# A change to a kernel

A Trainium2 kernel in Tile. Each change is traced through the code before it is run; then its result is given, and at the end why.

## The inputs

From the reference program:

~~~python
D_MODEL = 1024
BATCH = 1
SEQ = 2048
DEPTH = 1
GLA_HEADS = 4
GLA_VAL_WIDTH = D_MODEL // 2
GLA_DV = GLA_VAL_WIDTH // GLA_HEADS
GLA_DK = GLA_DV // 2
GLA_KEY_WIDTH = GLA_HEADS * GLA_DK
GLA_GATE_RANK = 16
GLA_TAU = 16.0
GLA_CHUNK = 64
ATT_WIDTH = D_MODEL - GLA_VAL_WIDTH
ATT_HEAD_DIM = 64
ATT_HEADS = ATT_WIDTH // ATT_HEAD_DIM
ROT_DIM = ATT_HEAD_DIM // 4
ROPE_THETA = 500000.0
DILATED_PATTERNS = ((128, 1), (512, 4), (2048, 16))
MIX_WIDTH = GLA_VAL_WIDTH + ATT_WIDTH
IN_WIDTH = 2 * GLA_KEY_WIDTH + 2 * GLA_VAL_WIDTH + 2 * GLA_GATE_RANK + 3 * ATT_WIDTH
MOE_GROUPS = 4
MOE_EXPERTS_PER_GROUP = 8
MOE_N_EXPERTS = MOE_GROUPS * MOE_EXPERTS_PER_GROUP
MOE_TOP_K = 2
MOE_D_FF = D_MODEL // 2
MOE_BLOCK = 128
EPS = 1e-6
NEG_INF = -1e30
kernel_name = 'hybrid_gla_dilated_attn_hier_moe'
_drawn_inputs = setup_inputs
def setup_inputs(seed: int = 0) -> dict:
    key = jax.random.key(seed)
    ks = jax.random.split(key, 18)
    def nrm(k, shape, scale):
        return jax.random.normal(k, shape, jnp.float32) * scale
    return {
        'x': nrm(ks[0], (BATCH, SEQ, D_MODEL), 1.0),
        'norm1_w': 1.0 + nrm(ks[1], (DEPTH, D_MODEL), 0.02),
        'w_in': nrm(ks[2], (DEPTH, D_MODEL, IN_WIDTH), D_MODEL ** -0.5),
        'gla_fwd_gate_w': nrm(ks[3], (DEPTH, GLA_GATE_RANK, GLA_KEY_WIDTH), GLA_GATE_RANK ** -0.5),
        'gla_fwd_gate_b': nrm(ks[4], (DEPTH, GLA_KEY_WIDTH), 0.1),
        'gla_bwd_gate_w': nrm(ks[5], (DEPTH, GLA_GATE_RANK, GLA_KEY_WIDTH), GLA_GATE_RANK ** -0.5),
        'gla_bwd_gate_b': nrm(ks[6], (DEPTH, GLA_KEY_WIDTH), 0.1),
        'gla_norm_w': 1.0 + nrm(ks[7], (DEPTH, GLA_DV), 0.02),
        'w_out': nrm(ks[8], (DEPTH, MIX_WIDTH, D_MODEL), MIX_WIDTH ** -0.5),
        'norm2_w': 1.0 + nrm(ks[9], (DEPTH, D_MODEL), 0.02),
        'router_group_w': nrm(ks[10], (DEPTH, D_MODEL, MOE_GROUPS), D_MODEL ** -0.5),
        'router_group_b': nrm(ks[11], (DEPTH, MOE_GROUPS), 0.01),
        'router_expert_w': nrm(ks[12], (DEPTH, MOE_GROUPS, D_MODEL, MOE_EXPERTS_PER_GROUP), D_MODEL ** -0.5),
        'router_expert_b': nrm(ks[13], (DEPTH, MOE_GROUPS, MOE_EXPERTS_PER_GROUP), 0.01),
        'expert_w_gate': nrm(ks[14], (DEPTH, MOE_N_EXPERTS, D_MODEL, MOE_D_FF), D_MODEL ** -0.5),
        'expert_w_up': nrm(ks[15], (DEPTH, MOE_N_EXPERTS, D_MODEL, MOE_D_FF), D_MODEL ** -0.5),
        'expert_w_down': nrm(ks[16], (DEPTH, MOE_N_EXPERTS, MOE_D_FF, D_MODEL), MOE_D_FF ** -0.5),
        'final_norm_w': 1.0 + nrm(ks[17], (D_MODEL,), 0.02),
    }
def setup_inputs(seed=0):
    import zlib
    import numpy as np
    out = dict(_drawn_inputs(seed))
    spreads = {}
    factors = {'router_group_b': 4.781, 'router_expert_b': 3.526, 'final_norm_w': 2.877}
    for name, (base, spread) in spreads.items():
        noise = np.random.default_rng([zlib.crc32(name.encode()), seed]).standard_normal(out[name].shape)
        drawn = base * np.exp(spread * noise) if base else spread * noise
        out[name] = __import__('jax').numpy.asarray(drawn.astype(out[name].dtype))
    for name, factor in factors.items():
        out[name] = (out[name] * factor).astype(out[name].dtype)
    return out
~~~

## The kernel

This version passes the check below. Parts that the changes do not touch are left out, as marked.

~~~python
import math
from contextlib import ExitStack
from itertools import zip_longest
import numpy as np
import concourse.bass as bass
import concourse.tile as tile
from concourse import mybir
from concourse.bass import ds
from concourse.masks import make_identity
from concourse._compat import with_exitstack
F32 = mybir.dt.float32
F32R = mybir.dt.float32r
# ... lines 13 to 19 left out
PSUM = bass.MemoryType.PSUM
DRAM = bass.MemoryType.DRAM
P = 128
S = 2048
D = 1024
KD = D // P
NQ = 4
TQ = S // NQ
# ... lines 28 to 30 left out
NWIDE = 16
# ... lines 32 to 46 left out
MAN = {mybir.EngineType.PE, mybir.EngineType.Activation, mybir.EngineType.DVE}
FDVE = (1, 3, 6, 8, 11, 13, 15)
WRB = 3
PRE_AT = 8
EARLY = {1: 13, 2: 13, 3: 15}
# ... lines 52 to 58 stand in the diff
    return ap.bitcast(F32)
def host_constants():
    t = np.arange(S, dtype=np.float32)
    inv = np.float32(500000.0) ** (-(np.arange(0, 16, 2, dtype=np.float32) / np.float32(16)))
    ang = t[:, None] * inv.astype(np.float32)[None, :]
    cos, sin = np.cos(ang).T.astype(np.float32), np.sin(ang).T.astype(np.float32)
    one, zero = np.ones((48, S), np.float32), np.zeros((48, S), np.float32)
    ropec = np.tile(np.concatenate([cos, cos, one], 0), (2, 1))
# ... lines 67 to 70 left out
    amask = np.concatenate(mid + [band(np.arange(128), np.arange(128))], 1)
    import ml_dtypes
    return {"ropec": np.ascontiguousarray(ropec), "ropes": np.ascontiguousarray(ropes),
            "amask": amask.astype(ml_dtypes.bfloat16)}
@with_exitstack
def tile_trunk(ctx, tc, x, norm1_w, w_in, gfw, gfb, gbw, gbb, gnw, w_out, norm2_w, rgw, rgb, rew, reb,
               ewg, ewu, ewd, fnw, ropec, ropes, amask, out):
    nc = tc.nc
    V, A, G, T, SY = nc.vector, nc.scalar, nc.gpsimd, nc.tensor, nc.sync
    dr = ctx.enter_context(tc.tile_pool(name="dr", bufs=1, space=DRAM))
# ... lines 81 to 87 stand in the diff
    ggS = scratch("gg", (S, 512))
# ... lines 89 to 95 stand in the diff
    uS2 = scratch("u2", (S, D))
    xS = scratch("xlist", (2, NE))
    cp = ctx.enter_context(tc.tile_pool(name="cp", bufs=1, reuse_waits="tile"))
    ident = cp.tile([P, P], F32, name="ident")
    make_identity(nc, ident)
    mhalf = cp.tile([P, 16], F32, name="mhalf")
# ... lines 102 to 107 left out
    def load_twice(eng, dst, src):
        for e in range(2):
            eng.dma_start(dst[64 * e:64 * e + 64], src)
    ident_swap = [(i + 8) % 16 if i < 16 else i for i in range(32)]
    def split(dst_hi, dst_lo, src, low=None):
        A.copy(dst_hi, src)
        (low or V).tensor_tensor(dst_lo, src, f32(dst_hi), op=ALU.subtract)
    def w_stat(pm, u, w, m0, m, cuts=1):
        ps = pm.tile([P, 512], F32, name="psm")
        (uh, ul), (wh, wl) = u, w
        for c in range(cuts):
            ts = slice(512 // cuts * c, 512 // cuts * (c + 1))
# ... lines 120 to 124 left out
    def x_stat(pm, u, w, i, n):
        ps = pm.tile([P, 512], F32, name="psm")
        (uh, ul), (wh, wl) = u, w
        sl = slice(i * P, (i + 1) * P)
        for k in range(KD):
            T.matmul(ps[:, :n], uh[:, k, sl], wh[:, k, :n], start=(k == 0), stop=False)
# ... lines 131 to 138 stand in the diff
        if p == 2:
            return (lambda t: t[:, b::16]), (lambda t: duo(t, b)), am[:, 768:896], 0
        st, c, j, nj = (1, 0, b, 16) if p == 0 else (4, *divmod(b, 4), 4)
        k0 = min(max(P * j - 64, 0), P * nj - 256)
# ... lines 143 to 171 stand in the diff
        wr = ca.enter_context(tc.tile_pool(name="wr", bufs=WRB, reuse_waits="tile"))
        pm = ca.enter_context(tc.tile_pool(name="pm", bufs=4, space=PSUM, reuse_waits="tile"))
        pool_w = {}
        def load_w(pool, c0, n, low=None):
            wh = pool.tile([P, KD, pool_w[pool]], F32R, name="wh")[:, :, :n]
            wl = pool.tile([P, KD, pool_w[pool]], F32R, name="wl")[:, :, :n]
            for k in range(0, KD, 2):
                raw = wr.tile([P, 2, 288], F32, name="wraw")[:, :, :n]
                SY.dma_start(raw, winr[:, k:k + 2, c0:c0 + n])
                split(wh[:, k:k + 2], wl[:, k:k + 2], raw, low)
            return wh, wl
        with ExitStack() as c1:
            wa = c1.enter_context(tc.tile_pool(name="wa", bufs=4, reuse_waits="tile"))
            ev = c1.enter_context(tc.tile_pool(name="ev", bufs=2, reuse_waits="tile"))
            xp = c1.enter_context(tc.tile_pool(name="xp", bufs=2, reuse_waits="tile"))
            sm = c1.enter_context(tc.tile_pool(name="sm", bufs=4, reuse_waits="tile"))
            pt = c1.enter_context(tc.tile_pool(name="pt", bufs=2, space=PSUM, reuse_waits="tile"))
# ... lines 189 to 193 left out
            def norm_tile(q, i):
                if i == 0:
                    U[q] = [up[q % 2].tile([P, KD, TQ], F32R, name=n) for n in ("uhi", "ulo")]
                xt = XT.pop((q, i))
                xs = xp.tile([P, D], F32, name="xs")
                ss = sm.tile([P, 1], F32, name="ss")
                A.activation(xs, xt, AF.Square, accum_out=ss)
# ... lines 201 to 205 left out
            def turn_tile(q, i, xs):
                uhi, ulo = U[q]
                for hf in range(2):
                    ps = pt.tile([P, 4, P], F32, name="pst")
                    for j in range(4):
                        k = 4 * hf + j
                        T.transpose(ps[:, j, :], xs[:, k * P:(k + 1) * P], ident)
                    split(uhi[:, 4 * hf:4 * hf + 4, i * P:(i + 1) * P], ulo[:, 4 * hf:4 * hf + 4, i * P:(i + 1) * P], ps)
# ... lines 214 to 216 left out
            def att_pair(q, u, w, m, name, j, cs, sn):
                dh, dl = (qS[:, 64:128], qS[:, 0:64]) if name == "q" else (khS, klS)
# ... lines 219 to 224 left out
                V.tensor_tensor(ra, ps, cs, op=ALU.mult)
                G.tensor_tensor(rb, rb, sn, op=ALU.mult)
                V.tensor_tensor(ra, ra, rb, op=ALU.add)
                split(hi, lo, ra)
                for src, dst in ((f32(hi), dh), (f32(lo), dl)):
                    for e in range(2):
                        G.dma_start(dst[2 * j + e, :, q * TQ:(q + 1) * TQ], src[64 * e:64 * e + 64])
            def rope_load(q):
                ct = [ev.tile([P, 512], F32, name=n) for n in ("cs", "sn")]
                for t, src in zip(ct, (ropec, ropes)):
# ... lines 235 to 241 stand in the diff
                x_load(0, i)
            xs = norm_tile(0, 0)
            for i in range(4):
                if i == 0:
                    wq.append(load_w(wa, C_AQ, 256, G))
# ... lines 247 to 251 left out
            for q in range(NQ):
                cs, sn = rope_load(q)
                xs = None
                for n in range(8):
                    if len(wq) < 4 and n % 2 == 0:
                        wq.append(load_w(wa, (C_AQ, C_AQ, C_AK, C_AK)[n // 2 + 1] + 256 * ((n // 2 + 1) % 2), 256))
# ... lines 258 to 261 left out
                        else:
                            turn_tile(q + 1, n // 2, xs)
                    att_pair(q, U[q], wq[n // 2], n % 2, "qk"[n // 4], n % 4, cs, sn)
        cg = ctx.enter_context(ExitStack())
        gr = cg.enter_context(tc.tile_pool(name="gr", bufs=1, side="right", reuse_waits="tile"))
# ... lines 267 to 272 stand in the diff
            V.memset(raw, 0.0)
            for i in range(0, 96, 32):
                SY.dma_start(raw[i:i + 16, :, 0:64], gfw[0].rearrange("r (g d) -> r g d", g=4))
                SY.dma_start(raw[i + 16:i + 32, :, 64:128], gbw[0].rearrange("r (g d) -> r g d", g=4))
            A.copy(w2, raw)
            V.tensor_tensor(w2[32:64], raw[32:64], f32(w2[32:64]), op=ALU.subtract)
# ... lines 279 to 283 left out
        def quarters():
            return [slice(512 * c, 512 * c + 512) for c in range(4)]
        def gla_decay(g, pS):
            tab = gr.tile([P, 2 * S], F32, name="tab")
            ta, tb = tab[:, 0:S], tab[:, S:2 * S]
            for sl in quarters():
                lr = gr.tile([96, 512], F32R, name="lr", bufs=2)
                G.dma_start(lr, lrS[:, sl])
                ps = pS.tile([P, 512], F32, name="psg")
                T.matmul(ps, w2[:, g, :], lr, start=True, stop=True)
                A.activation(ta[:, sl], ps, AF.Abs, bias=gb[:, g:g + 1])
                V.tensor_scalar(tb[:, sl], ps, gb[:, g:g + 1], 0.0, op0=ALU.add, op1=ALU.min)
                yield
            for f, kw in ((AF.Exp, {"scale": -1.0}), (AF.Ln, {"bias": 1.0})):
                for hf in range(2):
                    hs = slice(1024 * hf, 1024 * hf + 1024)
                    A.activation(ta[:, hs], ta[:, hs], f, **kw)
                    if f == AF.Exp:
                        yield
            dec = gr.tile([P, 32], F32, name="dec", bufs=2)
            e3 = tb.rearrange("p (n t) -> p n t", t=64)
            blocks = lambda t: t.rearrange("p (n t) -> p n t", t=64)
            for sl in quarters():
                G.tensor_tensor(tb[:, sl], tb[:, sl], ta[:, sl], op=ALU.subtract)
                yield
                for r, o in ((slice(0, 64), slice(None)), (slice(64, 128), slice(None, None, -1))):
                    V.tensor_tensor_scan(ta[r, sl][:, o], rm[r, o], tb[r, sl][:, o], 0.0,
                                         op0=ALU.mult, op1=ALU.add)
                A.activation(tb[:, sl], ta[:, sl], AF.Exp, scale=1.0 / 16)
                A.activation(ta[:, sl], ta[:, sl], AF.Exp, scale=-1.0 / 16)
                yield
# ... lines 315 to 317 left out
        with ExitStack() as c2:
            wp = c2.enter_context(tc.tile_pool(name="wp", bufs=2, reuse_waits="tile"))
            ev = c2.enter_context(tc.tile_pool(name="ev2", bufs=2, reuse_waits="tile"))
            lp = c2.enter_context(tc.tile_pool(name="lp", bufs=1, reuse_waits="tile"))
# ... lines 322 to 325 left out
            def load_quarter(q):
                uhi, ulo = [up[1 - q].tile([P, KD, TQ], F32R, name=n) for n in ("uhi", "ulo")]
                for k in range(0, KD, 2):
                    for t, src in ((uhi, uS[0]), (ulo, uS[1])):
                        coming.append((t[:, k:k + 2].rearrange("p k t -> p (k t)"), src[q][:, k * TQ:(k + 2) * TQ]))
# ... lines 331 to 336 left out
            def low_rank(q, lt):
                ps = pg1.tile([P, 512], F32, name="psg")
                for i in range(4):
                    T.transpose(ps[0:32, P * i:P * i + P], lt[:, i], ident)
                hi, lo = [ev.tile([P, 512], F32, name="ef")[0:32] for _ in range(2)]
                A.copy(hi.bitcast(F32R), ps[0:32])
                V.tensor_tensor(lo, ps[0:32], hi, op=ALU.subtract)
                for i, t in enumerate((hi, hi, lo)):
                    G.dma_start(lrS[32 * i:32 * i + 32, q * TQ:(q + 1) * TQ], t)
            def tok_group(q, u, w, dst, d0, n):
                e = ev.tile([P, 4, 256], F32, name="et")
                if n > 256:
                    lt = ev.tile([P, 4, 32], F32, name="el", bufs=1)
                for i in range(4):
                    ps = x_stat(pm, u, w, i, n)
                    if n > 256:
                        V.tensor_copy(lt[:, i], ps[:, 256:n])
# ... lines 354 to 359 left out
                if dst is ggS:
                    A.activation(e, e, AF.Silu)
                    eb = e.rearrange("p i (g n) -> p (i g) n", n=P)
                    G.tensor_tensor(eb, eb, nw2[:, None, :].to_broadcast([P, 8, P]), op=ALU.mult)
                    pump(6)
                if n > 256:
                    low_rank(q, lt)
                t0 = q * TQ
                G.dma_start(dst[t0:t0 + TQ, d0:d0 + 256].rearrange("(i p) n -> p i n", p=P), e)
            pa = c2.enter_context(tc.tile_pool(name="pa", bufs=2, reuse_waits="tile"))
            sp = c2.enter_context(tc.tile_pool(name="sp", bufs=4, reuse_waits="tile"))
            pS = c2.enter_context(tc.tile_pool(name="pS", bufs=3, space=PSUM, reuse_waits="tile"))
            MX = {}
            KK = [pa.tile([P, 2, S], F32R, name=f"kk{i}", bufs=1) for i in range(2)]
            for t in KK:
                G.memset(f32(t)[0:64, 1], 0.0)
            def maxima_load(h):
                aq = pa.tile([P, S], F32R, name="aq")
                kk = KK[h % 2]
                G.dma_start(aq, qS[h, 0:128])
                load_twice(G, kk[:, 0], khS[h])
                G.dma_start(kk[64:128, 1], klS[h])
                MX[h] = aq, kk
            def maxima(h):
                aq, kk = MX.pop(h)
                for p in range(3):
                    for b0 in range(0, 16, 2):
                        if p == 0 and b0 == 4 and h < 7:
                            maxima_load(h + 1)
                        ps = pS.tile([P, 512], F32, name="psS")
                        for i in range(2):
                            qa, ka, _, _ = block(p, b0 + i)
                            o = ps[:, i * 256:i * 256 + 256]
                            if p == 2:
                                T.matmul(o, qa(aq), kk[:, :, b0 + i::16], start=True, stop=True)
                            else:
                                T.matmul(o, qa(aq), ka(kk[:, 0]), start=True, stop=False)
                                T.matmul(o, qa(aq), ka(kk[:, 1]), start=False, stop=True)
                        for i in range(2):
                            o, n = ps[:, i * 256:i * 256 + 256], P if p == 2 else 256
                            ma = block(p, b0 + i)[2]
                            st = sp.tile([P, 256], F32, name="st")
                            col = p * 128 + h * 16 + b0 + i
# ... lines 403 to 410 stand in the diff
                    yield from maxima(h)
            work1 = all_maxima()
            decay_constants()
            pg1 = c2.enter_context(tc.tile_pool(name="pg1", bufs=1, space=PSUM, reuse_waits="tile"))
            decay0 = gla_decay(0, pg1)
            def pump(n):
                for _ in range(n):
# ... lines 418 to 424 left out
            nxt = load_w(wp, *jobs[0][1:3])
            for n, (q, c0, nc_, dst, d0) in enumerate(jobs):
                w = nxt
                if nc_ > 256 and q in (3, 1):
                    U[q // 2] = load_quarter(q // 2)
# ... lines 430 to 436 stand in the diff
                    nxt = load_w(wp, *jobs[n + 1][1:3])
                if d0 is None:
                    for m in range(2):
                        feat_group(q, U[q], w, 128 * m, 128, dst, 128 * m)
                        pump(3)
                else:
                    tok_group(q, U[q], w, dst, d0, nc_)
                if q == 0 and nc_ == 256:
                    for _ in range(3):
                        next(decay0, None)
            for _ in decay0:
# ... lines 448 to 452 left out
    with ExitStack() as cb:
        vp = cb.enter_context(tc.tile_pool(name="vp", bufs=3, reuse_waits="tile"))
        pp = cb.enter_context(tc.tile_pool(name="pp", bufs=PPB, reuse_waits="tile"))
        gp = cb.enter_context(tc.tile_pool(name="gp", bufs=1, reuse_waits="tile"))
        gs = cb.enter_context(tc.tile_pool(name="gs", bufs=2, reuse_waits="tile"))
        psS = cb.enter_context(tc.tile_pool(name="psS", bufs=PSS, space=PSUM, reuse_waits="tile"))
        psO = cb.enter_context(tc.tile_pool(name="psO", bufs=PSO, space=PSUM, reuse_waits="tile"))
        psG = cb.enter_context(tc.tile_pool(name="psG", bufs=PSG, space=PSUM, reuse_waits="tile"))
        BB = [[pb[e].tile([P, S], F32R, name=n) for n in ("bq", "bk")] for e in range(2)]
# ... lines 462 to 473 stand in the diff
            vt = vp.tile([P, 16, 64], F32, name="vt")
            cols = slice(64 * h, 64 * h + 64)
            if p == 0:
                SY.dma_start(vt, vS[:, cols].rearrange("(b p) n -> p b n", p=P))
            elif p == 1:
# ... lines 479 to 483 left out
        def wout_load(k):
            raw = vp.tile([P, D], F32, name="vt")
            SY.dma_start(raw, w_out[0, k * P:(k + 1) * P, :])
            t = pb[k // 4].tile([P, 2, D], F32R, name=("aq", "ak", "bq", "bk")[k % 4])
            A.copy(t[:, 0], raw)
            (G if k < 4 else V).tensor_tensor(t[:, 1], raw, f32(t[:, 0]), op=ALU.subtract)
            WO.append(t)
# ... lines 491 to 498 stand in the diff
                    yield h, 0, (b, b + 8)
                for b in range(8):
                    yield h, 1, (b, b + 8)
                for c in (0, 4, 1, 5, 2, 6, 3, 7):
                    yield h, 2, (c, c + 8)
        def att_scores(h, p, blocks):
            if h not in ATT:
                ATT[h] = att_load(h)
            aq, ak, bq, bk = ATT[h]
            ps = psS.tile([P, 512], F32, name="psS")
            pt = pp.tile([P, 512], F32, name="pt")
            sv, pv = [t.rearrange("p (e n) -> p e n", n=256) for t in (ps, pt)]
            m = [block(p, b)[2] for b in blocks]
            n, o = (P, P * (blocks[0] % 2)) if p == 2 else (256, 0)
            mask = lambda e, k: m[e][:, None, :].to_broadcast([P, k, n])
            if p or blocks[0] not in (0, 7):
                ATT["last"] = T.matmul(sv[:, :, o:o + n], identb, mask(0, 2), start=True, stop=False, skip_group_check=True)
            else:
                for e in range(2):
                    ATT["last"] = T.matmul(sv[:, e:e + 1, o:o + n], identb, mask(e, 1), start=(e == 0), stop=False, skip_group_check=True)
            for e, b in enumerate(blocks):
                ks, qs, _, _ = block(p, b)
                T.matmul(sv[:, e], ks(ak), qs(aq), start=False, stop=False, skip_group_check=True)
                T.matmul(sv[:, e], ks(bk), qs(bq), start=False, stop=True, skip_group_check=True)
            if p < 2:
                z = 16 >> 2 * p
                A.activation(pv.rearrange("p e (z l) -> p e l z", z=z), sv.rearrange("p e (l z) -> p e l z", z=z), AF.Exp, scale=0.125)
            else:
                A.activation(pv[:, :, 0:n], sv[:, :, o:o + n], AF.Exp, scale=0.125)
            return pt
        def att_values(h, p, blocks, pts):
            if (h, p) not in VAL:
# ... lines 531 to 545 stand in the diff
                cs = lambda k: slice(None) if p == 0 else slice(b // 4, 4 * k, 4)
                for m in range(2):
                    x, y = max(l0, 64 * m), min(l0 + n, 64 * m + 64)
                    if x < y:
# ... lines 550 to 580 stand in the diff
        def attention():
            steps = list(att_steps())
            pend = []
            LAG = ATT_LAG
            for t in range(len(steps) + LAG):
                if t < len(steps):
                    h, p, blocks = steps[t]
                    pend.append((h, p, blocks, att_scores(h, p, blocks)))
# ... lines 589 to 598 left out
                yield
                if t >= LAG:
                    h, p, blocks, pt = pend.pop(0)
                    if p < 2:
                        att_values(h, p, blocks, [pt])
                    elif t % 2 == LAG % 2:
                        ATT["even"] = blocks, pt
                    else:
                        b1, p1 = ATT.pop("even")
                        att_values(h, p, b1 + blocks, [p1, pt])
                    if (t - LAG) % 24 == 23:
                        att_out(h)
            for k in range(4, 8):
                wout_load(k)
                yield
        tri = gp.tile([P, 64], I8, name="tri")
        V.memset(tri, 1)
        for e, cmul, step in ((0, -1, 1), (1, 1, -1)):
            r = slice(64 * e, 64 * e + 64)
# ... lines 618 to 620 left out
        for i in range(2):
            t = gp.tile([P, 8, 64], F32, name=f"atb{i}")
            V.memset(t, 0.0)
            atb.append(t)
        mine = gp.tile([P, 2], F32, name="mine")
        V.memset(mine, 0.0)
        for e in range(2):
            r = slice(64 * e, 64 * e + 64)
            V.memset(mine[r, e:e + 1], 1.0)
        GL, GV = {}, {}
        def gla_load(g):
            rows = slice(64 * g, 64 * g + 64)
            GL[g] = qd, ki = [gp.tile([P, S], F32, name=n, bufs=2) for n in ("qd", "ki")]
# ... lines 634 to 638 left out
        def gla_values(g, i):
            GV[g][i] = v = gp.tile([P, 8, P], F32, name=f"gv{i}", bufs=2 if i in (0, 3) else 1)
# ... lines 641 to 643 left out
        def gla_prep(g):
            tab, dec = GD[g]
            ta, tb = tab[:, 0:S], tab[:, S:2 * S]
            qd, ki = GL[g]
            yield
            for i4 in range(4):
# ... lines 650 to 652 left out
                G.tensor_tensor(ke, kv, dec[:, 8 * i4:8 * i4 + 8, None].to_broadcast([P, 8, 64]), op=ALU.mult)
                V.scalar_tensor_tensor(qd[:, sl], qd[:, sl], 0.125, tb[:, sl], op0=ALU.mult, op1=ALU.mult)
                yield
            keT = [t.rearrange("p (i n) -> p i n", n=P) for t in (tb, ta)]
            for i4 in range(4):
                ps = psG.tile([P, 4, P], F32, name="psg")
                for i in range(4):
                    ii = 4 * i4 + i
                    T.transpose(ps[:, i, :], ta[:, ii * P:(ii + 1) * P], ident)
                A.activation(keT[0][:, 4 * i4:4 * i4 + 4], ps, AF.Identity, scale=mine[:, 0:1])
                V.tensor_scalar(keT[1][:, 4 * i4:4 * i4 + 4], ps, mine[:, 1:2], None, op0=ALU.mult)
                yield
            GD[g] = qd, ki, keT, dec
        def gla_scan(g):
            qd, ki, keT, dec = GD[g]
            cols = slice(128 * g, 128 * g + 128)
            v = GV[g]
            ss = gp.tile([P, 32, P], F32, name="ss")
# ... lines 671 to 673 left out
            for n8 in range(0, 31, GC):
# ... lines 675 to 687 left out
                yield
            GD[g] = qd, ki, v, ss
        def gla_out(g):
            qd, ki, v, ss = GD.pop(g)
            cols = slice(128 * g, 128 * g + 128)
            def scores(i4):
                sc = psG.tile([P, 8, 64], F32, name="psg")
                for n in range(8):
                    nn = 8 * i4 + n
                    for r in (slice(0, 64), slice(64, 128)):
                        T.matmul(sc[r, n], ki[r, 64 * nn:64 * nn + 64], qd[r, 64 * nn:64 * nn + 64],
                                 start=True, stop=True, skip_group_check=True)
                V.copy_predicated(atb[i4 % 2], tri[:, None, :].to_broadcast([P, 8, 64]), sc)
                return atb[i4 % 2]
            def values(i4, at):
                vi = v[i4]
                po = psG.tile([P, 4, P], F32, name="psg")
                for i in range(4):
                    for a in range(2):
                        for ci in range(2):
# ... lines 708 to 710 left out
                            T.matmul(po[64 * ci:64 * ci + 64, i, :], w, x, start=(a == 0), stop=(a == 1),
                                     skip_group_check=True)
                oe = gs.tile([P, 4, P], F32, name="oe")
                A.copy(oe, po)
                if i4 in (1, 2) and g < 3:
                    gla_values(g + 1, i4)
                return oe
            def gate_load(i4):
                sg = gs.tile([P, 4, P], F32, name="sg")
                SY.dma_start(sg, ggS[512 * i4:512 * i4 + 512, cols].rearrange("(i p) n -> p i n", p=P))
                return sg
            def gated(oe, sg):
                vr = gs.tile([P, 4], F32, name="vr")
                o2 = gs.tile([P, P], F32, name="o2", bufs=1)
                for i in range(4):
                    A.activation(o2, oe[:, i], AF.Square, accum_out=vr[:, i:i + 1])
# ... lines 727 to 729 left out
            def scaled(oe, vr, sg):
                for i in range(4):
                    V.scalar_tensor_tensor(oe[:, i], oe[:, i], vr[:, i:i + 1], sg[:, i], op0=ALU.mult, op1=ALU.mult)
            as_ = scores(0)
            yield
            done = None
            for i4 in range(4):
                sg = gate_load(i4)
                nxt = scores(i4 + 1) if i4 < 3 else None
                yield
                oe = values(i4, as_)
# ... lines 741 to 743 left out
                yield
                vr = gated(oe, sg)
                scaled(oe, vr, sg)
                done = glaS[512 * i4:512 * i4 + 512, cols].rearrange("(i p) n -> p i n", p=P), oe
                yield
            A.dma_start(*done)
        def both(a, b):
            live = [a, b]
            while live:
                for x in list(live):
                    try:
                        next(x)
                        yield
                    except StopIteration:
                        live.remove(x)
        def gla_ready(g):
            if g < 4:
                if g:
                    yield from gla_decay(g, psG)
                yield from gla_prep(g)
        def all_gla():
# ... lines 765 to 767 left out
            for _ in range(GLA_WAIT):
                yield
            yield from gla_ready(0)
            for g in range(4):
                yield from gla_scan(g)
                if g < 3:
                    gla_load(g + 1)
                yield from both(gla_out(g), gla_ready(g + 1))
# ... lines 776 to 786 stand in the diff
                next(work2, None)
                cred -= 1
        for _ in work2:
            pass
    cg.close()
    dp = ctx.enter_context(tc.tile_pool(name="dp", bufs=1, side="right", reuse_waits="tile"))
    iota32 = dp.tile([P, NE], F32, name="iota32")
    G.iota(iota32, pattern=[[1, NE]], base=0, channel_multiplier=0, allow_small_or_imprecise_dtypes=True)
    iotar = dp.tile([P, ROWS], F32, name="iotar")
    G.iota(iotar, pattern=[[1, ROWS]], base=0, channel_multiplier=0, allow_small_or_imprecise_dtypes=True)
    tok1 = dp.tile([P, 16], F32, name="tok1")
    G.iota(tok1, pattern=[[P, 16]], base=1, channel_multiplier=1, allow_small_or_imprecise_dtypes=True)
# ... lines 799 to 818 left out
    for w in wide:
        seq.append(w)
        if w not in close:
            seq.append(narrow.pop(0))
    seq += range(NE - NLAST, NE)
    todo = []
    for n, r in enumerate(seq):
# ... lines 826 to 831 left out
    RAW, CH, DL, regs, used = {}, {}, {}, {}, set()
# ... lines 833 to 837 left out
    def raw_load(i):
# ... lines 839 to 841 left out
        part = lambda w: w[0][ds(regs[r], 1) if r >= NFIX else slice(r, r + 1)].rearrange("o (c k p) f -> p (o c) k f", p=P, k=2)[:, c]
        raw = RAW[i] = raw_slot(i % NRAW)
        if kind == "up":
            one = SY.dma_start(raw[:, 0:2], part(ewg))
            DL[i] = SY.dma_start(raw[:, 2:4], part(ewu)).ins
        else:
            one = SY.dma_start(raw.rearrange("p (k n) f -> p k (n f)", k=2), part(ewd))
            DL[i] = one.ins
        if i >= NRAW:
            tc.add_manual_dep(one.ins, DL[i - (LQ if i > NRAW + LEAD or i < NRAW + 2 else LQ0)].name, mybir.DependencyInfo(mybir.DependencyClass.Sync, mybir.DependencyReason.DATA))
# ... lines 852 to 855 left out
    def parts(i, high, low=None):
# ... lines 857 to 860 left out
        def lower():
            low.tensor_tensor(lo, raw, f32(hi), op=ALU.subtract)
# ... lines 863 to 865 left out
    with ExitStack() as cc:
        wo = cc.enter_context(tc.tile_pool(name="wo", bufs=1, reuse_waits="tile"))
        mp = cc.enter_context(tc.tile_pool(name="mp", bufs=2, reuse_waits="tile"))
        rs_ = cc.enter_context(tc.tile_pool(name="rs", bufs=2, reuse_waits="tile"))
        pco = cc.enter_context(tc.tile_pool(name="pco", bufs=4, space=PSUM, reuse_waits="tile"))
# ... lines 871 to 877 left out
        V.tensor_tensor(pick, ident[:, 0:36], ident[:, 64:100], op=ALU.add)
# ... lines 879 to 886 left out
        G.affine_select(out=upper, in_=upper, pattern=[[1, P]], compare_op=ALU.is_gt, fill=0.0, base=0,
                        channel_multiplier=-1)
# ... lines 889 to 895 left out
        G.iota(eint, pattern=[[0, 1]], base=0, channel_multiplier=1)
        kint = wo.tile([P, 1], I32, name="kint")
        V.tensor_scalar(kint, eint, 5, 1, op0=ALU.arith_shift_right, op1=ALU.bitwise_and)
        V.tensor_scalar(eint, eint, 31, None, op0=ALU.bitwise_and)
# ... lines 900 to 904 left out
        V.tensor_scalar(first, ecol, float(NFIX), 2e6, op0=ALU.is_lt, op1=ALU.mult)
        V.tensor_tensor(first, first, ecol, op=ALU.subtract)
# ... lines 907 to 912 left out
        V.memset(lg[:, :, 4:8], -3e38)
# ... lines 914 to 916 left out
        def mix_load(i):
# ... lines 918 to 927 left out
            for j in range(4):
                T.transpose(ps[:, j, :], gl[:, j * P:(j + 1) * P], ident)
            split(mh[:, 0:4], ml[:, 0:4], ps)
            split(mh[:, 4:8], ml[:, 4:8], at)
            C[i] = (xt, mh, ml)
        def mix_out(i):
            t0 = i * P
            xt, mh, ml = C.pop(i)
            po = [pco.tile([P, 512], F32, name="po") for _ in range(2)]
            for k in range(KD):
                for n in range(2):
                    T.matmul(po[n], mh[:, k], WO[k][:, 0, 512 * n:512 * n + 512], start=(k == 0), stop=False)
# ... lines 940 to 969 left out
        def route(i):
            uT, sq = C.pop(i)
            pr = pcr.tile([P, 512], F32, name="pr")
            for k in range(KD):
                T.matmul(pr[64 * (k % 2):64 * (k % 2) + 64, P:2 * P], wr[:, k], uT[:, k], start=(k < 2), stop=(k >= KD - 2),
                         skip_group_check=True)
            lt = rs_.tile([P, P], F32, name="lt")
# ... lines 977 to 1015 left out
        def place(i):
# ... lines 1017 to 1021 left out
            for kk in range(2):
                a_ = 2 * i + kk
                jk = rs_.tile([P, NE], F32, name="jk")
                V.scalar_tensor_tensor(jk, pk[:, 32 * kk:32 * kk + 32], 1.0, oh[:, a_], op0=ALU.mult, op1=ALU.mult,
                                       accum_out=pos[:, a_:a_ + 1])
# ... lines 1027 to 1071 left out
        for e, ps in ((0, pi), (1, pw)):
# ... lines 1073 to 1093 left out
    with ExitStack() as ce:
# ... lines 1095 to 1098 left out
        pg = ce.enter_context(tc.tile_pool(name="pg", bufs=6, space=PSUM, reuse_waits="tile"))
        po_ = ce.enter_context(tc.tile_pool(name="po_", bufs=1, space=PSUM, reuse_waits="tile"))
        ptp = ce.enter_context(tc.tile_pool(name="ptp", bufs=1, space=PSUM, reuse_waits="tile"))
        XT, XW, XG, UP, HM, HW, DN = {}, {}, {}, {}, {}, {}, {}
# ... lines 1103 to 1138 left out
        def up(r, c):
            xh, xl = XT[r]
            if c == 0:
                UP[r] = [pg.tile([P, 512], F32, name="pg") for _ in range(2)]
                UP[r].append(po_.tile([P, 512], F32, name="po") if r < NWIDE else None)
# ... lines 1144 to 1199 left out
        def down(r, c, beside=False):
            hh, hl, ww, yp = DN[r]
            if c == 0:
                yp += [pg.tile([P, 512], F32, name="pg") for _ in range(2)]
                if ww is not None:
                    yp.append(pg.tile([P, 512], F32, name="pg") if beside else po_.tile([P, 512], F32, name="po"))
# ... lines 1206 to 1231 left out
        def down_out_side(r):
            _, _, ww, yp = DN.pop(r)
# ... lines 1234 to 1239 left out
            for n in range(2):
                cs = slice(512 * n, 512 * n + 512)
# ... lines 1242 to 1279 left out
            V.scalar_tensor_tensor(t["ps"], iota32, 128.0, t["ps"], op0=ALU.mult, op1=ALU.add)
# ... lines 1281 to 1363 left out
        G.iota(iotaf, pattern=[[1, D]], base=0, channel_multiplier=0, allow_small_or_imprecise_dtypes=True)
# ... lines 1365 to 1483 left out
def kernel(**inputs):
# ... lines 1485 to 1489 left out
    for name, a in given:
        a = np.ascontiguousarray(a)
        arrays[f"in_{name}_dram"] = a
        args.append(nc.dram_tensor(f"in_{name}_dram", a.shape, mybir.dt.from_np(a.dtype), kind="ExternalInput").ap())
    args.append(nc.dram_tensor("out_0_dram", (1, S, D), F32, kind="ExternalOutput").ap())
# ... lines 1495 to 1498 left out
~~~

## The check

Each version is built for the chip and then run in the instruction-level simulator with its race detector on. The run must end, and the outputs must be finite and agree with the reference within bounds. A version can fail by a data race, a semaphore race, a deadlock, NaN or inf, wrong values, a read of memory that it has not written, or a refusal by the build. The simulator fills memory that was never written with NaN and refuses most reads of bytes that still belong to an earlier tile. Tile gives a tile its slot at its first write; tiles of one tag take their slots in the order in which the code first writes them, while other ready work may be reordered; a deadlock over slots is found when the kernel is built.

## Change 1, to the kernel above

~~~diff
--- before.py
+++ after.py
@@ -52,7 +52,7 @@
 EARLY_LOW = {1: 14, 2: 15, 3: 15}
 NRAW, NSPL, CRAW = 8, 4, 6
 PPB = 5
-PSS, PSO, PSG = 3, 1, 2
+PSS, PSO, PSG = 4, 1, 2
 C_GQ, C_GK, C_GV, C_GG, C_LR = 0, 256, 512, 1024, 1536
 C_AQ, C_AK, C_AV = 1568, 2080, 2592
 def f32(ap):
@@ -81,7 +81,7 @@
     def scratch(name, shape, dt=F32):
         return dr.tile(list(shape), dt, name="s_" + name)
     uS = [scratch("uhi", (NQ - 2, P, KD * TQ)), scratch("ulo", (NQ - 2, P, KD * TQ))]
-    qS = scratch("q", (8, 129, S))
+    qS = scratch("q", (8, 130, S))
     khS, klS = scratch("khi", (8, 64, S)), scratch("klo", (8, 64, S))
     vS = scratch("v", (S, 512))
     gvS = scratch("gv", (S, 512))
@@ -89,7 +89,7 @@
     gqS = scratch("gq", (256, S))
     gkS = scratch("gk", (256, S))
     lrS = scratch("lr", (96, S))
-    maxS = scratch("max", (3, 8, S))
+    lseS = scratch("lse", (3, 8, S))
     attS = scratch("att", (512, S))
     glaS = scratch("gla", (S, 512))
     hS = scratch("h", (S, D))
@@ -131,8 +131,6 @@
             T.matmul(ps[:, :n], uh[:, k, sl], wl[:, k, :n], start=False, stop=False)
             T.matmul(ps[:, :n], ul[:, k, sl], wh[:, k, :n], start=False, stop=(k == KD - 1))
         return ps
-    nm = cp.tile([P, 384], F32, name="nm")
-    am = cp.tile([P, 896], BF16, name="am")
     def duo(t, c):
         return t.rearrange("p (l c) -> p c l", c=16)[:, c - c % 2:c - c % 2 + 2, :]
     def block(p, b):
@@ -143,29 +141,46 @@
         v = (P * j - k0) // 64
         return (lambda t: t[:, c::st][:, P * j:P * j + P]), (lambda t: t[:, c::st][:, k0:k0 + 256]), \
             am[:, 256 * v:256 * v + 256], k0 * st // 16
-    def joint_max(half, pS, tiles):
+    def joint_lse(half, pS, tiles):
         hs = slice(4 * half, 4 * half + 4)
+        three = lambda t: t[0:64, 0:384].rearrange("q (a t) -> q a t", a=3)
+        V_l = tiles(0)[:, 0:192].rearrange("p (a c) -> p a c", a=3)
+        mine = lambda t: t.rearrange("p (a c) -> p a c", a=3)[:, :, 64 * half:64 * half + 64]
+        A.activation(V_l, mine(zt), AF.Ln)
+        V.tensor_tensor(V_l, V_l, mine(nm), op=ALU.subtract)
         ps = pS.tile([P, 512], F32, name="psS")
         for p in range(3):
-            T.transpose(ps[0:64, p * P:p * P + P], nm[:, p * P + 64 * half:p * P + 64 * half + 64], ident)
-        lt = tiles(0)[0:64, 0:384].rearrange("q (a t) -> q a t", a=3)
+            T.transpose(ps[0:64, p * P:p * P + P], V_l[:, p], ident)
+        lt = three(tiles(1))
         V.tensor_copy(lt, ps[0:64, 0:3 * P].rearrange("q (a t) -> q a t", a=3))
         for p in range(3):
-            SY.dma_start(maxS[p, hs].rearrange("h (b t) -> (h b) t", b=16), lt[:, p])
+            SY.dma_start(lseS[p, hs].rearrange("h (b t) -> (h b) t", b=16), lt[:, p])
         yield
-        R, R2 = [tiles(n)[0:64, 0:384].rearrange("q (a t) -> q a t", a=3) for n in (1, 0)]
-        SY.dma_start(R[:, 0, :], maxS[0, hs].rearrange("h (s t) -> (h s) t", s=16))
+        R, R2 = [three(tiles(n)) for n in (2, 1)]
+        SY.dma_start(R[:, 0, :], lseS[0, hs].rearrange("h (s t) -> (h s) t", s=16))
         for h in range(4):
             for p, c in ((1, 4), (2, 16)):
                 SY.dma_start(R2[16 * h:16 * h + 16, p - 1, :].rearrange("s (c l) -> s c l", c=c),
-                             maxS[p, 4 * half + h].rearrange("(c s l) -> s c l", c=c, s=16))
+                             lseS[p, 4 * half + h].rearrange("(c s l) -> s c l", c=c, s=16))
         yield
         for p, c in ((1, 4), (2, 16)):
-            V.tensor_tensor(R[:, 0, :].rearrange("p (l c) -> p l c", c=c), R[:, 0, :].rearrange("p (l c) -> p l c", c=c),
-                            R2[:, p - 1, :].rearrange("p (c l) -> p l c", c=c), op=ALU.min)
-        mr = tiles(2)[0:64, 0:P].bitcast(F32R)
-        V.tensor_copy(mr, R[:, 0])
-        SY.dma_start(qS[hs, 128].rearrange("h (s t) -> h s t", s=16), f32(mr))
+            V.tensor_copy(R[:, p, :].rearrange("p (l c) -> p l c", c=c),
+                          R2[:, p - 1, :].rearrange("p (c l) -> p l c", c=c))
+        row4 = tiles(3)
+        M, Z, Lh, Ll = [row4[0:64, P * n:P * n + P] for n in range(4)]
+        V.tensor_tensor(M, R[:, 0], R[:, 1], op=ALU.max)
+        V.tensor_tensor(M, M, R[:, 2], op=ALU.max)
+        V.tensor_tensor(R, R, M[:, None, :].to_broadcast([64, 3, P]), op=ALU.subtract)
+        A.activation(R, R, AF.Exp)
+        V.tensor_tensor(Z, R[:, 0], R[:, 1], op=ALU.add)
+        V.tensor_tensor(Z, Z, R[:, 2], op=ALU.add)
+        yield
+        A.activation(Z, Z, AF.Ln)
+        V.tensor_tensor(Z, Z, M, op=ALU.add)
+        V.tensor_scalar(Z, Z, -8.0, None, op0=ALU.mult)
+        split(Lh.bitcast(F32R), Ll.bitcast(F32R), Z)
+        for i, t in ((0, Lh), (1, Ll)):
+            SY.dma_start(qS[hs, 128 + i].rearrange("h (s t) -> h s t", s=16), t)
         yield
     with ExitStack() as ca:
         up = [ca.enter_context(tc.tile_pool(name=n, bufs=1, reuse_waits="tile")) for n in ("up0", "up1")]
@@ -235,7 +250,6 @@
                     SY.dma_start(t, src[:, q * TQ:(q + 1) * TQ])
                 return ct
             A.dma_start(n1b, row_bcast(norm1_w, D))
-            A.dma_start(am, amask)
             wq = []
             pool_w[wa] = 256
             for i in range(2):
@@ -267,6 +281,9 @@
         w2 = gr.tile([96, 4, P], F32R, name="w2")
         gb = gr.tile([P, 4], F32, name="gb")
         rm = gr.tile([P, 512], BF16, name="rm")
+        nm, zt = [gr.tile([P, 384], F32, name=n) for n in ("nm", "zt")]
+        am = gr.tile([P, 896], BF16, name="am")
+        A.dma_start(am, amask)
         GD = {}
         def decay_constants():
             raw = gr.tile([P, 2 * S], F32, name="tab")[0:96, 0:512].rearrange("r (g d) -> r g d", g=4)
@@ -403,8 +420,11 @@
                             if p == 2:
                                 V.tensor_tensor(st[:, :n], o[:, 0:n], ma, op=ALU.add)
                                 o, ma = o[:, n:2 * n], st[:, :n]
-                            V.tensor_tensor_reduce(st[:, :n], o, ma, scale=-1.0, scalar=3e38, op0=ALU.add, op1=ALU.min,
+                            V.tensor_tensor_reduce(st[:, :n], o, ma, scale=-0.125, scalar=3e38, op0=ALU.add, op1=ALU.min,
                                                    accum_out=nm[:, col:col + 1])
+                            je = sp.tile([P, 256], BF16, name="je", bufs=2)
+                            A.activation(je[:, :n], st[:, :n], AF.Exp, bias=nm[:, col:col + 1], scale=-1.0,
+                                         accum_out=zt[:, col:col + 1])
                         yield
             def all_maxima():
                 for h in range(8):
@@ -430,7 +450,7 @@
                 for _ in range(min(2, len(coming))):
                     G.dma_start(*coming.pop(0))
                 if nc_ > 256 and q == 1:
-                    lse = joint_max(0, pS, lambda n: lp.tile([P, 512 if n < 2 else P], F32, name=("lt", "R", "mr")[n]))
+                    lse = joint_lse(0, pS, lambda n: lp.tile([P, (192, 384, 384, 512)[n]], F32, name=f"lse{n}"))
                 if q == 1 and n % 2 == 0:
                     next(lse, None)
                 if n + 1 < len(jobs):
@@ -462,12 +482,12 @@
         for bq, bk in BB:
             for t, one in ((bq, 0.0), (bk, 1.0)):
                 G.memset(f32(t)[0:64], 0.0)
-                V.memset(f32(t)[0:1], one)
+                V.memset(f32(t)[0:2], one)
         def att_load(h):
             aq, ak = [pb[h % 2].tile([P, S], F32R, name=n) for n in ("aq", "ak")]
             bq, bk = BB[h % 2]
             load_twice(SY, f32(ak), khS[h])
-            for t, src in ((aq, qS[h, 0:128]), (bk[64:128], klS[h]), (bq[64:128], qS[h, 64:128]), (bq[0:1], qS[h, 128:129])):
+            for t, src in ((aq, qS[h, 0:128]), (bk[64:128], klS[h]), (bq[64:128], qS[h, 64:128]), (bq[0:2], qS[h, 128:130])):
                 SY.dma_start(f32(t), src)
             return aq, ak, bq, bk
         def val_load(h, p):
@@ -491,8 +511,6 @@
         ATT, VAL, OUTS = {}, {}, {}
         identb = gp.tile([P, P], BF16, name="identb")
         V.tensor_copy(identb, ident)
-        ones32 = gp.tile([P, 32], F32, name="ones32")
-        V.memset(ones32, 1.0)
         def att_steps():
             for h in range(8):
                 for b in range(8):
@@ -531,15 +549,12 @@
                 VAL[h, p] = val_load(h, p)
             vt = VAL[h, p]
             if h not in OUTS:
-                OUTS[h] = psO.tile([P, 2, 512], F32, name="pso"), psO.tile([P, 512], F32, name="psz"), set()
-            po, pz, begun = OUTS[h]
+                OUTS[h] = psO.tile([P, 2, 512], F32, name="pso"), set()
+            po, begun = OUTS[h]
             po = po.rearrange("p m (c l) -> p m c l", c=8)
-            pz = pz.rearrange("p (c l) -> p c l", c=4)
-            val, tot = [], []
+            val = []
             for e, b in enumerate(blocks):
                 if p == 2:
-                    src = pts[e // 2][:, 256 * (e % 2):256 * (e % 2) + P]
-                    tot.append((b // 4, (b % 4,), src))
                     continue
                 l0, src = block(p, b)[3], pts[0][:, 256 * e:256 * e + 256]
                 n = 16 if p == 0 else 64
@@ -550,31 +565,16 @@
                         for hf in range(2):
                             val.append((hf, b, (m, cs(2), slice(x - 64 * m, y - 64 * m)),
                                         src[:, P * hf:P * hf + P].rearrange("p (c l) -> p c l", l=n)[:, :, x - l0:y - l0]))
-                for a in range(4):
-                    tot.append((a, (cs(1) if p == 0 else b // 4, slice(l0, l0 + n)), src[:, 64 * a:64 * a + 64]))
             if p == 2:
-                val = [(b // 8, b, (m, b % 8), tot[e][2][:, 64 * m:64 * m + 64]) for m in range(2) for e, b in enumerate(blocks)]
+                val = [(b // 8, b, (m, b % 8), pts[e // 2][:, 256 * (e % 2) + 64 * m:256 * (e % 2) + 64 * m + 64]) for m in range(2) for e, b in enumerate(blocks)]
             for hf, b, d, src in val:
                 T.matmul(po[64 * hf:64 * hf + 64][(slice(None),) + d], vt[:, b], src, start=(d[0], hf) not in begun, stop=True,
                          skip_group_check=True)
                 begun.add((d[0], hf))
-            for a, d, src in tot:
-                T.matmul(pz[32 * a:32 * a + 32][(slice(None),) + d], ones32, src, start=a not in begun, stop=True,
-                         skip_group_check=True)
-                begun.add(a)
         def att_out(h):
-            po, pz, _ = OUTS.pop(h)
-            E = G if h < 7 else V
-            rz = vp.tile([P, 512], F32, name="rz", bufs=1)
+            po, _ = OUTS.pop(h)
             acc = vp.tile([P, 2, 512], F32, name="acc", bufs=1)
             A.copy(acc.rearrange("p a (c m l) -> p m a c l", m=2, l=64), po.rearrange("p m (a c l) -> p m a c l", a=2, l=64))
-            V.reciprocal(rz, pz)
-            for a in range(2):
-                rr = vp.tile([P, 512], F32, name="rr", bufs=1)
-                for hf in range(2):
-                    for f in range(2):
-                        E.tensor_copy(rr[64 * hf + 32 * f:64 * hf + 32 * f + 32], rz[64 * hf + 32 * a:64 * hf + 32 * a + 32])
-                E.tensor_tensor(acc[:, a], acc[:, a], rr, op=ALU.mult)
             for hf in range(2):
                 SY.dma_start(attS[64 * h:64 * h + 64, 1024 * hf:1024 * hf + 1024],
                              acc[64 * hf:64 * hf + 64].rearrange("p a n -> p (a n)"))
@@ -776,11 +776,12 @@
         ATT[0] = att_load(0)
         VAL[0, 0] = val_load(0, 0)
         work2 = all_gla()
-        work3 = joint_max(1, psS, lambda n: gs.tile([P, P], F32, name="o2", bufs=1) if n == 2
-                          else gs.tile([P, 4, P], F32, name=("oe", "sg")[n]).rearrange("p i n -> p (i n)"))
+        lz = gp.tile([P, 192], F32, name="lz")
+        work3 = joint_lse(1, psS, lambda n: gs.tile([P, 4, P], F32, name=(None, "oe", "sg", "sg")[n]).rearrange("p i n -> p (i n)")
+                          if n else lz)
         cred = 0.0
         for n, _ in enumerate(attention()):
-            if n in (2, 8, 20):
+            if n in (2, 8, 14, 20):
                 next(work3, None)
             cred += GLA_RATE
             while cred >= 1:
~~~

### Trace

1. The hunks in order.
   - `PSS` goes from 3 to 4 (PSUM tag `psS` of the attention phase).
   - `qS` goes from 129 to 130 rows per head.
   - `maxS` becomes `lseS`, same shape.
   - `nm` (1536 B) and `am` (1792 B) leave `cp`.
   - `joint_max` becomes `joint_lse`: four segments instead of three, four tile indices, and it reads `zt`.
   - The `am` load is removed from the first phase. `gr` gains `nm`, `zt`, `am` and the load.
   - `maxima` uses scale -0.125 and gains an Exp into `je` with its sum into `zt`.
   - The `lp` tiles become `lse0` to `lse3`.
   - `bk` rows 0:2 become one, and `bq[0:2]` is loaded from `qS[h, 128:130]`.
   - `ones32`, `psz`, the `tot` matmuls and the reciprocal block go.
   - `lz` is added, and `work3` is stepped at 2, 8, 14, 20.

2. PSUM, attention phase. Before: psS 3 + pso 2 (`[P, 2, 512]` is 4 KiB) + psz 1 + psG 2 = 8 banks. After: 4 + 2 + 2 = 8. The maxima phase keeps pm 4 + pS 3 + pg1 1 = 8. Both fit exactly.

3. Names and lifetime. `block` reads `am` as a closure variable. Its first printed calls are in `maxima`, after `A.dma_start(am, amask)`. The last are in `att_scores`, ahead of `cg.close()`. `nm` and `zt` are last read by the second `joint_lse`, at step 2 of attention, also before that close. Closed for the printed lines.

4. Softmax sum in `maxima`. The reduce writes st = -0.125·(o + mask) and its minimum, nm = -max/8. The new line gives exp(-st + nm) = exp(s/8 - max/8), at most 1, so the row sum lies in 1..256. For p = 2, `st` first takes `o[:, 0:n] + ma`, then the reduce adds the second half, so `st` again holds the full score. `je` is bf16, but the accumulator adds the fp32 results, as the Trainium skill's activation-table page states. `zt` keeps fp32. The bias is a [P, 1] column of `nm` written by VectorE one instruction earlier on another engine; both are tiles, so the dependence is tracked. `je` is never read, and its two slots free after the write.

5. Do the two passes see the same scores? `maxima` has aq = (q low, q high), kk[:,0] = k high twice, and kk[:,1] = zero and k low. The scores pass has ak = k high twice, bk[64:128] = k low, bq[64:128] = q high. Both sum ql·kh + qh·kh + qh·kl plus the same `am` mask, added once by VectorE and once through `identb`. The roles of the 128-slice and 256-slice are swapped between queries and keys, which a symmetric band permits and which the old shift did not depend on. The band is 64 each way around each query, and the 256 columns of a middle block start at k0 = P·j - 64; a first block has v = 0, a middle one v = 1, the last v = 2. Is every key of a query inside its 256 columns? Query 0 of middle block j reaches P·j - 64 = k0. Query 127 reaches P·j + 191, the last column. The `band` definition is left out; a symmetric window of half-width 64 matches those bounds.

6. `joint_lse` segment 1. `mine(zt)` is columns 64·half to +64 of each 128-wide plane, the same columns as `p * 128 + h * 16 + b` for four heads. V_l = ln z - nm = ln z + max/8. Shape [P, 3, 64] takes 192 floats. Transposing [128, 64] gives [64, 128] in one bank at 3 × 512 B. Each `zt` column is written before the same `yield` as its `nm` column, so readiness equals that of `nm`. Closed.

7. Segments 2 and 3. For p = 1, storage is c·512 + l with token 4l + c. Row s takes l = 32s..32s+31, and `"p (l c)"` places token 128s + 4l + c. For p = 2, c = 16 and l = 8, likewise. R plane 0 comes by DMA, planes 1 and 2 by the copies. All three are written before `max`. M, the subtract, Exp and Z follow with legal shapes; every operand starts at partition 0. Z is 1..3, so Ln is finite.

8. Segment 4. Z = -8·L, split to a rounded high part and a remainder. Lh + Ll lands in rows 128 and 129. In the scores pass bk[0:2] = 1 and bq[0:2] holds both, so exp(0.125·(s - 8L)) = exp(s/8 - L), already normalised over all three patterns. The old denominator also summed all three patterns with duplicates, so the reference quantity is the same. Rows 2:64 stay zero on both sides. The `V.memset` on 0:2 overlaps a `G.memset`, and Tile orders the pair.

9. Are four steps of the first `joint_lse` taken? The job list is left out. The printed constants give widths 256: GQ, GK, GV twice, GG once, 1280 to 1568 (288 wide with the low rank), AV twice, which is 8 jobs a quarter. `lse` is bound only at the 288-wide job of q == 1, and `next(lse, None)` runs at even n. If quarters take 8 consecutive jobs, q = 1 starts at an even n and the 288-wide job must be first, otherwise the first even n would use an unbound name. Even n then occur four times, for example 16, 18, 20, 22. Four calls run segments 1 to 4, and the stores into `qS` precede `ATT[0] = att_load(0)`. The count is enough by one exact match.

10. Second half: n = 2, 8, 14, 20 runs all four segments. Head 4 starts at step 96, so its rows 128:130 exist first, unless a left-out prefetch runs before step 20.

11. Slots in `gs`, 2 each for the tags `oe` and `sg`. `lt` takes an `oe`, R an `sg`, R2 an `oe`, and `row4` another `sg`. R and `row4` must be live together, since M (in `row4`) is subtracted from R. Can a GLA `sg` block this? One allocated between steps 8 and 14 would be consumed by `scaled`, which needs neither R nor `row4`, so its slot returns. The printed prep alone yields 9 times and the scan more, so `gate_load` is probably later anyway. From 14 to 20 only `row4` is held, and its last readers need no GLA tile. In `lp`, `lse1` is used twice with one slot; `lt`'s readers are the DMAs out, issued before R2 is loaded. No cycle.

12. SBUF, maxima phase. Growth: `zt` 1536, `je` 1024, `lp` from 4608 to 768 + 1536 + 1536 + 2048 = 5888 (+1280); 3840 B in all. Printed tiles after the change: up 65536, wr 6912, wp 36864 (at width 288), gr tab 16384 + w2 2048 + gb 32 + rm 1024 + lr 4096 + dec 256, ev 4096 + 8192 + 512, pa 16384 + 32768, sp 4096 + 1024, ident and mhalf 576, `nw2` about 512, nm/am/zt 4864, lp 5888. The sum is 212064 B against about 208 KiB. That leaves about 750 B for small tiles in left-out lines. It fits on the printed lines, narrowly. The attention phase loses rz, rr and ones32 (4224 B) and gains lz and zt (2304 B).

13. `att_values`: `pts[e // 2][:, 256 * (e % 2) + 64 * m : ...]` equals the old `tot[e][2]` slice. The `begun` keys for `po` are unchanged, so start flags hold. `att_out` copies `po` to `acc` and stores it, with nothing left to divide.

14. Weighing. No fault follows from the printed lines. The largest exposures are the margin of about 750 B and small exp/ln errors that no longer cancel between numerator and denominator ahead of routing. The riskiest new access is the read of `qS[h, 128:130]`, closed by the four even-n calls and by `if n in (2, 8, 14, 20)`. The forecast is that it passes.

Verdict before the run: it passes the check (chance of passing: 80 in 100).

### Result

The version passed the check. It also gave the right result on a Trainium2 chip.

## Why change 1 passed

A near version deadlocked:

~~~text
DeadlockException: Deadlock detected!
Tile sg_8559 (needed by I-8566, InstTensorTensor from kernel.py::174) is waiting for a slot of tag 'sg' (without tag= or offset=, a tile's tag is its name) of pool 'gs' (bufs=2); all of that tag's slots are held by sg_8446, sg_8558.
Tile gv0_11171 (needed by I-11172, InstDMACopy from kernel.py::641) is waiting for a slot of tag 'gv0' (without tag= or offset=, a tile's tag is its name) of pool 'gp' (bufs=2); all of that tag's slots are held by gv0_10021, gv0_8896.
[cut]
~~~

From that version to this one:

~~~diff
--- before.py
+++ after.py
@@ -167,5 +167,6 @@
             V.tensor_copy(R[:, p, :].rearrange("p (l c) -> p l c", c=c),
                           R2[:, p - 1, :].rearrange("p (c l) -> p l c", c=c))
-        M, Z, Lh, Ll = [tiles(3)[0:64, P * n:P * n + P] for n in range(4)] if half else [tiles(3 + n)[0:64] for n in range(4)]
+        row4 = tiles(3)
+        M, Z, Lh, Ll = [row4[0:64, P * n:P * n + P] for n in range(4)]
         V.tensor_tensor(M, R[:, 0], R[:, 1], op=ALU.max)
         V.tensor_tensor(M, M, R[:, 2], op=ALU.max)
@@ -450,5 +451,5 @@
                     G.dma_start(*coming.pop(0))
                 if nc_ > 256 and q == 1:
-                    lse = joint_lse(0, pS, lambda n: lp.tile([P, (192, 384, 384, P)[min(n, 3)]], F32, name=f"lse{n}"))
+                    lse = joint_lse(0, pS, lambda n: lp.tile([P, (192, 384, 384, 512)[n]], F32, name=f"lse{n}"))
                 if q == 1 and n % 2 == 0:
                     next(lse, None)
~~~

The tightest place is the second `joint_lse`, whose `R` and `row4` come from pool `gs`, tag `sg`, with two slots. `R` is `tiles(2)`, one `sg`. It is read by `V.tensor_tensor(Z, R[:, 0], R[:, 1], op=ALU.add)` and its last plane by the next add. `M` must live until `V.tensor_tensor(Z, Z, M, op=ALU.add)`. So `R` and the holder of `M` occupy both slots together.

`row4 = tiles(3)` is called once, and `M, Z, Lh, Ll` are four 128-column slices of its 512 columns. The demand is therefore exactly two.

The near version wrote `[tiles(3)[0:64, P * n:P * n + P] for n in range(4)] if half`. That calls `tiles(3)` four times and makes four `sg` tiles. `Z`'s first write needs a third slot while `R` and `M` are still to be read by it or after it. The message says that sg_8559, needed by I-8566, an `InstTensorTensor`, waits while sg_8446 and sg_8558 hold the tag. Counted from the hunk header, line 174 of that version is `V.tensor_tensor(Z, R[:, 0], R[:, 1], op=ALU.add)`, the first write of `Z`; `R` and `M` are both still needed there, so the waiting tile is `Z` and the two holders are `R` and `M`. The gv0_11171 wait is likely a consequence, since GLA work stands behind the stuck instruction.

The rule is from the message and the stated slot behaviour: a tile keeps its slot until its last access. In the `half == 0` call that version gave `M`, `Z`, `Lh` and `Ll` separate `lp` names, so those four shared no slot.

The trace in hindsight. The forecast was right. Step 11 decided it: it mapped `lt`, `R`, `R2` and `row4` to `oe`, `sg`, `oe`, `sg`, saw that `R` and `row4` must be live together, and found two slots enough. It did not count the calls of `tiles(3)`, and step 14 ranked the `qS[h, 128:130]` read as riskiest instead. Step 9 rested on the left-out job list, step 5 on the left-out `band`, step 12 on left-out small tiles, and the `gate_load` timing in step 11 on a guess. The pass settles that the four `next(lse, None)` calls suffice, that SBUF fits, and that the normalised scores stay within bounds in the simulator; the chip result was right too.

To carry over. When a helper gets scratch tiles through a callback into a shared tag, count the callback's calls, comprehensions included, and compare the tiles live at once with that tag's `bufs`. Slices of one tile cost one slot; a call per slice costs one each.
